# A change to a kernel

A Trainium2 kernel in raw Bass. Each change is traced through the code before it is run; then its result is given, and at the end why.

## The inputs

From the reference program:

~~~python
D_MODEL = 1024
BATCH = 1
SEQ = 256
DEPTH = 4
N_MIXERS = 3
EXPAND = 2
D_INNER = EXPAND * D_MODEL
CONF_KERNEL = 31
SHORT_KERNEL = 3
FOX_HEADS = 16
FOX_HEAD_DIM = D_INNER // FOX_HEADS
Q_BLOCK = 128
NORM_EPS = 1e-6
N_A = (DEPTH + 2) // 3
N_B = (DEPTH + 1) // 3
N_C = DEPTH // 3
DEPTH_2 = 1
HEAD_DIM = 64
REL_BUCKETS = 32
REL_MAX_DIST = 2048
A_HEADS = 8
A_IDX_HEADS = 4
A_IDX_DIM = 64
A_TOPK_MAX = 256
B_HEADS = 8
B_KV_HEADS = 2
B_GROUP = B_HEADS // B_KV_HEADS
B_CMP_LEN = 32
B_CMP_STRIDE = 16
B_SEL_LEN = 64
B_SEL_TOPK_MAX = 16
B_WINDOW = 512
B_Q_BLOCK = 64
C_GROUPS = ((128, 1), (512, 4), (2048, 16))
C_HEADS_PER_GROUP = 4
C_HEADS = C_HEADS_PER_GROUP * len(C_GROUPS)
C_PAD = 2048
REL_HEADS = A_HEADS + B_HEADS + C_HEADS
D_FF = ((8 * D_MODEL + 3 * 256 - 1) // (3 * 256)) * 256
IN_TOTAL = sum(IN_SIZES)
_gather_rows = jax.vmap(lambda a, i: a[i])
_drawn_inputs = setup_inputs
def setup_inputs(seed=0):
    out = dict(first_inputs(seed))
    for name, value in second_inputs(seed + 1).items():
        if name != "x":
            out[name + "_2"] = value
    return out
def setup_inputs(seed=0):
    import zlib
    import numpy as np
    out = dict(_drawn_inputs(seed))
    spreads = {}
    factors = {'a_conv_b': 3.17,
     'a_ln_b': 5.69,
     'b_q_norm': 3.242,
     'b_k_norm': 3.532,
     'qk_norm_g_2': 2.785}
    for name, (base, spread) in spreads.items():
        noise = np.random.default_rng([zlib.crc32(name.encode()), seed]).standard_normal(out[name].shape)
        drawn = base * np.exp(spread * noise) if base else spread * noise
        out[name] = jnp.asarray(drawn.astype(out[name].dtype))
    for name, factor in factors.items():
        out[name] = (out[name] * factor).astype(out[name].dtype)
    return out
~~~

## The kernel

This version passes the check below. Parts that the changes do not touch are left out, as marked.

~~~python
from contextlib import ExitStack
import numpy as np
import concourse.bass as bass
from concourse import mybir
F32 = mybir.dt.float32
F32R = mybir.dt.float32r
ALU = mybir.AluOpType
ACT = mybir.ActivationFunctionType
AX = mybir.AxisListType.X
P = 128
S = 256
TB = S // P
# ... lines 13 to 78 left out
def program(nc, t, out):
    ctx = ExitStack()
    with ctx:
# ... lines 82 to 88 left out
        def sem(name):
            return ctx.enter_context(nc.semaphore(name))
# ... lines 91 to 121 left out
        def mixt(i):
            if i < 8:
                return sqb[:, i:i + 2, :]
            if i < 20:
                return wide[:, (8 + i) * S:(10 + i) * S].rearrange("p (k t) -> p k t", t=S)
            return qk_tiles[:, i - 4:i - 2, :]
# ... lines 128 to 294 left out
                q = n_hi[h] - 1
                if q >= HALVES:
                    act.wait_ge(half_done, splits[q - HALVES] + 1)
                nc.scalar.copy(piece(whi, h)[:, :, 0:n], src).then_inc(hi_done, 1)
        def lo_to(eng, engine, at, mine, done, h_last):
            while at[0] <= min(h_last, len(halves) - 1):
                h = at[0]
                u, src, k, n, dve = halves[h]
                if is_split(h) and dve == mine:
                    eng.wait_ge(hi_done, n_hi[h])
                    engine.tensor_tensor(piece(wlo, h)[:, :, 0:n], src, piece(whi, h)[:, :, 0:n].bitcast(F32),
                                         ALU.subtract).then_inc(done, 1)
                at[0] += 1
        def lo_dve_to(dve, h_last):
            lo_to(dve, nc.vector, dve_at, True, lo_dve, h_last)
        def lo_pool_to(pool, h_last):
            lo_to(pool, nc.gpsimd, pool_at, False, lo_pool, h_last)
        groups = []
        def group(free):
            groups.append(free)
            return len(groups) - 1
        def take_bank(pe, g):
            if g >= 2:
                wait(pe, *groups[g - 2])
            return bank[g % 2]
        NPH = 6
        def plan_out(w, nk, dve="all", late="all"):
            return [(kb, g, unit_in(w[kb * D:(kb + 1) * D, :], [(2 * g * P, 2 * P)], late if kb else dve))
                    for kb in range(nk // KD) for g in range(4)]
        def plan_out_ffn(w):
            return [[(k0, unit_rows(w, k0, min(4, KF - k0), d * 512, 512, 2)) for k0 in range(0, KF, 4)] for d in range(2)]
        u_done, sg_done, sz_done = sem("u_done"), sem("sg_done"), sem("sz_done")
        tmp_done, tap_done, conv_done = sem("tmp_done"), sem("tap_done"), sem("conv_done")
        raw_done, m0_done, shift_done = sem("raw_done"), sem("m0_done"), sem("shift_done")
        mean_done, sqd_done, sqm_done = sem("mean_done"), sem("sqd_done"), sem("sqm_done")
        var_done, dc_done = sem("var_done"), sem("dc_done")
        lstd_done, dn_done, act_done = sem("lstd_done"), sem("dn_done"), sem("act_done")
        pad_done, pool_sum = sem("pad_done"), sem("pool_sum")
        def plan_conf(ph, j):
            w = t["a_w_in"][j]
            n = {"ph": ph, "j": j}
            n["vg"], n["z"] = [], []
            def z_group(i):
                free = group((sz_done, j * 8 + i + 1)) if i in (2, 5, 6, 7) else None
                n["z"].append((free, unit_in(w, [(2 * E + i * 2 * P, 2 * P)], plain=True)))
            for c in range(KE):
                n["vg"].append((group((u_done, j * KE + c + 1)), unit_in(w, [(c * P, P), (E + c * P, P)], True, plain=(ph == 0 or c > 0))))
                if c in (10, 14):
                    z_group((10, 14).index(c))
            for i in range(2, 8):
                z_group(i)
            n["out"] = plan_out(t["a_w_out"][j], KE)
            return n
        f_raw, f_sq, f_ss, f_std, f_rr = sem("f_raw"), sem("f_sq"), sem("f_ss"), sem("f_std"), sem("f_rr")
        f_rb, f_n, f_c, f_e = sem("f_rb"), sem("f_n"), sem("f_c"), sem("f_e")
        f_bk, f_ev = sem("f_bk"), sem("f_ev")
        FOX_PAIRS = [("z", 0), ("v", 0), ("v", 1), ("z", 1), ("v", 2), ("z", 2), ("v", 3), ("z", 3)]
        def evicted(kind, h):
            return (f_ev, 2 * FOX_PAIRS.index((kind, h // 4)) + 2)
        def plan_fox(ph):
            w = t["b_w_in"][0]
            n = {"ph": ph}
            n["f"] = unit_in(w, [(4 * E, FH)], ALL)
            n["qk"] = [[unit_rows(w, 2 * i, 2, (G % 2) * E + G // 2 * 8 * P, 8 * P, 1) for i in range(4)] for G in range(4)]
            n["slots"] = []
            for s, (kind, i) in enumerate(FOX_PAIRS):
                c0 = (3 if kind == "z" else 2) * E + i * 4 * P
                n["slots"] += [(kind, i, s, a, unit_rows(w, 4 * a, 4, c0, 4 * P, 2)) for a in range(2)]
            n["obank"] = (0, 1, 2, 3)
            n["out"] = plan_out(t["b_w_out"][0], KE, True, True)
            return n
        c_cg, c_cu, c_sz = sem("c_cg"), sem("c_cu"), sem("c_sz")
        def plan_short(ph):
            w = t["c_w_in"][0]
            n = {"ph": ph, "uc": [], "bz": []}
            for c in range(KE):
                n["uc"].append((group((c_cu, c + 1)), unit_in(w, [(c * P, P), (2 * E + c * P, P)], ALL)))
                n["bz"].append((group((y_raw, 32 + c + 1)), unit_in(w, [(E + c * P, P), (3 * E + c * P, P)], ALL)))
            n["out"] = plan_out(t["c_w_out"][0], KE)
            return n
# ... lines 375 to 381 stand in the diff
            w = t["w_in_2"][0]
            kv = [OFF_KV + 128 * i for i in range(6)]
            order = [("raw", [(OFF_AK, HD), (OFF_IK, HD)]),
                     ("raw", [(OFF_IQ, 2 * P)])]
            order += [("raw", [(i * 2 * P, 2 * P)]) for i in range(2)]
            order += [("nat", [(OFF_AV, HD), (kv[3], P), (OFF_IW, IDX_H), (OFF_BG, 3 * B_H)]),
                      ("cmp", [(kv[0], P), (kv[1], P)])]
            order += [("raw", [(OFF_BQ + i * 2 * P, 2 * P)]) for i in range(2)]
            order += [("keys", [(kv[2], P), (kv[4], P)])]
            order += [("raw", [(OFF_CQ + i * 2 * P, 2 * P)]) for i in range(3)]
            order += [("raw", [(OFF_CK + i * 2 * P, 2 * P)]) for i in range(3)]
            order += [("nat", [(kv[5], P)])] + [("nat", [(OFF_CV + i * 2 * P, 2 * P)]) for i in range(3)]
            n = {"ph": ph, "in": []}
            for i, (kind, segments) in enumerate(order):
                u = (unit_rows(w, 0, KD, segments[0][0], 2 * P, 4, False) if i in NAT_SPLIT
                     else unit_in(w, segments, i < 6 and ALL, plain=(kind == "nat")))
                n["in"].append((kind, group((m_ev, i + 1) if i < 4 else (m_raw, i - 3)), u))
            n["mix"] = [(group((m_mix, 8 * i + 2 * d + 2)), unit_in(w, [(OFF_MIX + br * D + d * 2 * P, 2 * P)], ALL if br == 0 else True))
                        for i, br in enumerate((2, 1, 0)) for d in range(4)]
            n["br"] = []
            for name, nk, y0, l0 in (("c", 2, 8, (12, 13)), ("b", 4, 10, (14, 15, 20, 21)), ("a", 4, 14, (8, 9, 10, 11))):
                ys = [(y0 + k) % KE for k in range(nk)]
                per = HALF // (nk * 2 * P)
                us = [unit_block(t[f"w_branch_{name}_2"][0], nk, c0, ALL if name == "c" or (name, c0) == ("b", 0) else True) for c0 in range(0, D, UNIT // nk)]
                at = [h for u in us for h in (first_half[u], first_half[u] + 1)]
                for d in range(4):
                    n["br"].append((at[d // per], d % per * 2 * P, d % per == per - 1, list(zip(ys, l0))))
            n["out"] = plan_out(t["w_out_2"][0], KD)
            n["by_k"] = True
            return n
        h_silu = sem("h_silu")
        def plan_ffn(ph):
            w = t["w_ffn_in_2"][0]
            n = {"ph": ph}
            n["gu"] = [(group((y_raw, 64 + i + 1)), unit_in(w, [(i * P, P), (FF + i * P, P)], ALL)) for i in range(KF)]
            n["out"] = plan_out_ffn(t["w_ffn_out_2"][0])
            return n
        conf0 = plan_conf(0, 0)
        fox = plan_fox(1)
        short = plan_short(2)
        conf1 = plan_conf(3, 1)
        mixers = plan_mixers(4)
        ffn = plan_ffn(5)
        GAIN = [0, 2, 3, 1, 4, 5]
        rms_bank = [bank[7 if ph in (0, 2) else 3 if ph == 1 else 2] for ph in range(NPH)]
        def rms_square(act, ph, g):
            act.wait_ge(x_done, 4 * ph + g + 1)
            nc.scalar.activation(sqb[:, 2 * g:2 * g + 2, :], xT[:, 2 * g:2 * g + 2, :], ACT.Square).then_inc(sq_done, 1)
        sq_folded = sem("sq_folded")
        def rms_fold(dve, ph, i):
            dve.wait_ge(sq_done, 4 * ph + i + 2)
            wait(dve, sq_folded, 2 * ph - 1 if i else 0)
            nc.vector.tensor_tensor(sqb[:, 0:2, :], sqb[:, 0:2, :], sqb[:, 2 * i + 2:2 * i + 4, :], ALU.add).then_inc(sq_folded, 1)
        RAW = (1, 2, 3, 4, 5)
        RESPLIT = (1, 2, 4, 5)
        RAW_USED = {2: 0, 4: 3, 5: 6}
        RAW_EV = {1: 0, 2: 1, 3: 4, 5: 5}
        def raw_high(act, ph, g):
            act.wait_ge(x_done, 4 * ph + g + 1)
            for k in (2 * g, 2 * g + 1):
                nc.scalar.activation(xh[:, k, :], xT[:, k, :], ACT.Identity, scale=norm_g(GAIN[ph], k)).then_inc(rh_done, 1)
        def raw_low(dve, ph, g):
            for k in (2 * g, 2 * g + 1):
                dve.wait_ge(rh_done, KD * RAW.index(ph) + k + 1)
                nc.vector.scalar_tensor_tensor(xl[:, k, :], xT[:, k, :], norm_g(GAIN[ph], k), xh[:, k, :].bitcast(F32),
                                               ALU.mult, ALU.subtract).then_inc(rl_done, 1)
        def rr_both():
            return rr[:, 0:S].unsqueeze(1).to_broadcast((P, 2, S))
        def gain_copy(act):
            act.wait_ge(gain_tr, 1)
            nc.scalar.copy(cols[:, 0:16], bank[4][:, 0:16]).then_inc(rows_copied, 1)
        def early_rows_copy(act):
            act.wait_ge(set_done, 1)
            nc.scalar.copy(cols[:, 88:184], bank[5][:, 0:96]).then_inc(rows_copied, 1)
            act.wait_ge(set_done, 2)
            nc.scalar.copy(convw[:, 0:496], bank[6][:, 0:496]).then_inc(rows_copied, 1)
        def late_rows_copy(act):
            act.wait_ge(set_done, 3)
            nc.scalar.copy(cols[:, 16:88], bank[6][:, 16:88])
            nc.scalar.copy(cols[:, 184:232], bank[6][:, 184:232]).then_inc(rows_copied, 1)
# ... lines 462 to 511 left out
        def first_norm_dve(dve):
# ... lines 513 to 518 left out
            nc.vector.tensor_tensor(x_total, x_part[:, 0, :], x_part[:, 1, :], ALU.add).then_inc(ss_done, 1)
# ... lines 520 to 667 left out
        def wide_add(dve, m, to, copied, added):
            for i, o in enumerate(wide_banks(m)):
                dve.wait_ge(copied, 2 * m + i + 1)
                nc.vector.tensor_tensor(to[:, i * S:(i + 1) * S], o[:, 0:S], to[:, i * S:(i + 1) * S], ALU.add).then_inc(added, 1)
# ... lines 672 to 761 left out
        def out_dve(dve, n):
            end = n["out"][-1][0]
            for kb, g, u in n["out"]:
                if kb < end or g < 3:
                    dve_ahead(dve, u)
                if kb == end:
# ... lines 768 to 772 left out
                    nc.vector.tensor_tensor(xT[:, 2 * g:2 * g + 2, :], out_bank(n, g)[:, :].rearrange("p (a t) -> p a t", t=S),
                                            xT[:, 2 * g:2 * g + 2, :], ALU.add).then_inc(x_done, 1)
# ... lines 775 to 782 left out
        def out_dve_ffn(dve, n):
            for d in range(2):
                for _, u in n["out"][d]:
                    dve_ahead(dve, u)
                for tb in range(TB):
# ... lines 788 to 791 left out
                    for c in range(2):
                        cs = slice(d * 512 + c * S, d * 512 + (c + 1) * S)
                        nc.vector.tensor_tensor(xnat[:, tb, cs], bank[4 + 2 * d + tb][:, c * S:(c + 1) * S], xnat[:, tb, cs],
                                                ALU.add).then_inc(set_dve, 1)
# ... lines 796 to 910 left out
        def conf_pool(pool, n):
            j = n["j"]
            lo_pool_to(pool, last(n["vg"][0][1]))
            for c in range(KE):
                first = (j * KE + c) * TAPS_POOL
                for i in range(2, TAPS_POOL):
                    if i == TAPS_POOL // 2 and c + 1 < KE:
                        lo_pool_to(pool, ahead(n["vg"][c + 1][1]))
# ... lines 919 to 928 left out
                    nc.gpsimd.tensor_tensor(to, a, tmp[:, (first + i) % 4, :], ALU.add)\
                        .then_inc(tap_done, 3 if i == 3 else 1)
                pool.wait_ge(tap_done, first + TAPS_POOL)
                nc.gpsimd.tensor_tensor(accp[:, c % 2, 0, :], accp[:, c % 2, 0, :], accp[:, c % 2, 1, :], ALU.add).then_inc(pool_sum, 1)
            for c in range(KE):
                if c in OUT_BESIDE:
                    lo_pool_to(pool, last(n["out"][OUT_BESIDE[c]][2]))
# ... lines 936 to 938 left out
            lo_pool_to(pool, last(n["out"][-1][2]))
        def conf_dve(dve, n):
# ... lines 941 to 962 left out
            def join(gi):
                cs = TILE_GROUPS[gi]
                for a, c in enumerate(cs):
# ... lines 966 to 968 left out
                    if len(cs) == 2:
                        nc.vector.tensor_tensor(yb[:, c, :], acc[gi % 2][:, a, :], accp[:, c % 2, 0, :], ALU.add).then_inc(done, 1)
                        continue
                    chain(dve, nc.vector.tensor_tensor(yb[:, c, :], acc[gi % 2][:, 0, :], accp[:, c % 2, 0, :], ALU.add))
                    dve.wait_ge(step, ended[gi][1])
                    nc.vector.tensor_tensor(yb[:, c, :], acc[gi % 2][:, 1, :], yb[:, c, :], ALU.add).then_inc(done, 1)
            def shifted(c):
                dve.wait_ge(raw_done, 3 * j + c + 1)
                nc.vector.tensor_tensor(yb[:, c, :], yb[:, c, :], shift, ALU.add).then_inc(conv_done, 1)
            gated(0)
            dve.wait_ge(rows_copied, 3)
            for gi, cs in enumerate(TILE_GROUPS):
# ... lines 981 to 988 left out
                for i in range(TAPS_DVE * len(cs)):
# ... lines 990 to 1007 left out
                    if prev[a] is None and c >= 3 and (pair or a == 1):
                        ins = nc.vector.scalar_tensor_tensor(to[:, a, :], src, w, shift, ALU.mult, ALU.add)
                    elif prev[a] is None:
                        ins = nc.vector.tensor_scalar(to[:, a, :], src, w, None, ALU.mult)
                    else:
                        dve.wait_ge(step, prev[a])
                        ins = nc.vector.scalar_tensor_tensor(to[:, a, :], src, w, to[:, a, :], ALU.mult, ALU.add)
# ... lines 1015 to 1029 left out
            chain(dve, nc.vector.tensor_reduce(l_sums, sums, AX, ALU.add))
# ... lines 1031 to 1042 left out
            def centre(q):
                nc.vector.tensor_tensor(yb[:, 2 * q:2 * q + 2, :], yb[:, 2 * q:2 * q + 2, :], both(3), ALU.add).then_inc(dc_done, 1)
# ... lines 1045 to 1164 left out
        def scores_dve(dve, A, j):
            job = A.jobs[j]
            r = j % 3
            for i, part in enumerate(job["parts"]):
# ... lines 1169 to 1174 left out
                for tb, (c0, c1) in enumerate(spans(part)):
                    bias = A.slot(p)[:, c0:c1] if "lay" in part else part["bias"](tb)
                    nc.vector.tensor_tensor_reduce(A.slot(p)[:, c0:c1], bank[2 + p % 2][:, c0:c1], bias, 1.0,
                                                   -3.0e38, ALU.add, ALU.max, mstat[:, r, 3 * tb + i:3 * tb + i + 1])\
# ... lines 1179 to 1214 left out
        def scores_pair_dve(dve, A, J, i):
            dve.wait_ge(A.s_ready, A.first[2 * J] + 2 * i + 2)
            wait(dve, A.nm_done, 2 * J)
            for a in range(2):
# ... lines 1219 to 1222 left out
                for tb, (c0, c1) in enumerate(spans(part)):
                    nc.vector.tensor_tensor_reduce(A.slot(p)[:, c0:c1], bank[2 + a][:, c0:c1], part["bias"](tb), 1.0,
                                                   -3.0e38, ALU.add, ALU.max, mstat[:, j % 3, 3 * tb + i:3 * tb + i + 1])\
# ... lines 1226 to 1240 left out
        def norm_dve(dve, A, j):
# ... lines 1242 to 1247 left out
            if job.get("joint"):
                chain(dve, nc.vector.tensor_reduce(jstat[:, r, 2:4], s, AX, ALU.add))
# ... lines 1250 to 1334 left out
        def lay_forget(at, tb, h):
            mask = cst[:, C_MASK + P:C_MASK + S] if tb == 0 else cst[:, C_MASK:C_MASK + S]
            return nc.vector.scalar_tensor_tensor(at, yb[:, h, 0:(tb + 1) * P], c_cols[:, tb * FH + h:tb * FH + h + 1], mask,
                                                  ALU.add, ALU.add)
# ... lines 1339 to 1439 left out
        def fox_dve(dve, n):
# ... lines 1441 to 1445 left out
            nc.vector.tensor_tensor(c_sel, ident[:, 0:64], ident[:, 64:P], ALU.add).then_inc(f_c, 1)
# ... lines 1447 to 1460 left out
            for G in range(4):
                for i, u in enumerate(n["qk"][G]):
# ... lines 1463 to 1465 left out
                    if (G, i) == (0, 1):
                        dve.wait_ge(f_e, 4)
                        chain(dve, nc.vector.scalar_tensor_tensor(cneg, fw[:, 0, :], 0.0, fw[:, 1, :], ALU.min, ALU.subtract))
                        nc.vector.tensor_tensor_scan(csum, ones[0:FH, 0:1].to_broadcast((FH, S)), cneg, 0.0, ALU.mult, ALU.add).then_inc(f_c, 1)
# ... lines 1470 to 1674 left out
        def short_dve(dve, n):
# ... lines 1676 to 1678 left out
            for c in range(KE):
# ... lines 1680 to 1698 left out
                for k in range(1, SHORT):
                    chain(dve, nc.vector.scalar_tensor_tensor(cac[:, c % 2, :], cup[:, c % 2, k:k + S], short_w(k, c),
                                                              cac[:, c % 2, :], ALU.mult, ALU.add))
# ... lines 1702 to 1732 left out
        NU = len(mixers["in"])
# ... lines 1734 to 1815 left out
        def mix_copy(act, n, f, a):
            u = n["mix"][f][1]
            act.wait_ge(half_done, hs(u)[a] + 1)
            nc.scalar.copy(mixt(2 * f)[:, a, :], mix_bank(n, f, a)[:, S:2 * S]).then_inc(mix_copied, 1)
        def mix_add(dve, n, f, a):
            dve.wait_ge(mix_copied, 2 * f + a + 1)
            nc.vector.tensor_tensor(mixt(2 * f)[:, a, :], mix_bank(n, f, a)[:, 0:S], mixt(2 * f)[:, a, :], ALU.add).then_inc(m_mix, 1)
# ... lines 1823 to 1852 left out
        def mixers_act(act, n):
# ... lines 1854 to 1970 left out
            def gates(p):
                nc.scalar.activation(mixt(2 * p), mixt(2 * p), ACT.Sigmoid).then_inc(mix_s, 1)
            act.wait_ge(m_mix, 24)
            for p, (h, _, _, _) in enumerate(n["br"]):
# ... lines 1975 to 1986 left out
        def mix_high(act, d2):
            act.wait_ge(mixed, d2 + 1)
            nc.scalar.copy(m_hl[:, 2 * d2:2 * d2 + 2, :], mixt(2 * (8 + d2))).then_inc(mh_done, 1)
        def mix_low(dve, d2):
            dve.wait_ge(mh_done, d2 + 1)
            nc.vector.tensor_tensor(m_hl[:, KD + 2 * d2:KD + 2 * d2 + 2, :], mixt(2 * (8 + d2)),
                                    m_hl[:, 2 * d2:2 * d2 + 2, :].bitcast(F32), ALU.subtract).then_inc(ml_done, 2)
        def mixers_dve(dve, n):
# ... lines 1995 to 2017 left out
            for q in range(2):
# ... lines 2019 to 2024 left out
                for g in range(B_G):
                    i = nc.vector.tensor_tensor(cblk[q][:, :, g, :].rearrange("p l n -> p n l"), src[g],
                                                pos.unsqueeze(1).to_broadcast((P, NCMP, LC)), ALU.add)
# ... lines 2028 to 2031 left out
            for m in range(8):
# ... lines 2033 to 2040 left out
                else:
                    nc.vector.scalar_tensor_tensor(at, rel4[:, m % 4, 0:w], vflat[:, tb, V_IW + h:V_IW + h + 1], at,
                                                   ALU.mult, ALU.add).then_inc(i_a, 1)
            dve.wait_ge(i_a, 8)
            for tb in range(TB):
                at = isc[:, 0:P] if tb == 0 else isc[:, P:3 * P]
                mk = cst[:, C_MASK + P:C_MASK + S] if tb == 0 else cst[:, C_MASK:C_MASK + S]
                nc.vector.tensor_tensor(at, at, mk, ALU.add).then_inc(i_a, 1)
# ... lines 2049 to 2055 left out
                    nc.vector.max(best[:, tb, :], at).then_inc(i_top, 1)
                    cnt += 1
                    done[tb] = cnt
                for tb in range(TB):
                    at = isc[:, 0:P] if tb == 0 else isc[:, P:3 * P]
                    wait(dve, i_top, done[tb])
                    nc.vector.match_replace(at, best[:, tb, :], at, -3.0e38).then_inc(i_top, 1)
                    cnt += 1
                    done[tb] = cnt
            dve.wait_ge(i_top, cnt)
            for tb in range(TB):
                at = slice(0, P) if tb == 0 else slice(P, 3 * P)
                nc.vector.tensor_scalar(amask[:, at], isc[:, at], -2.0e38, NEG, ALU.is_gt, ALU.mult).then_inc(i_m, 1)
            nc.vector.tensor_copy(ident_r, ident).then_inc(i_m, 1)
            dve.wait_ge(m_std, 1)
            nc.vector.reciprocal(rr[:, :], std[:, :]).then_inc(m_rr, 1)
            dve.wait_ge(m_std, 2)
            chain(dve, nc.vector.reciprocal(kstd, kstd))
            dve.wait_ge(k_c, 4)
            nc.vector.scalar_tensor_tensor(kcT, kraw, cols[:, QK2 + 3:QK2 + 4], kstd, ALU.mult, ALU.mult).then_inc(k_fin, 1)
            for i, (at, part, other) in enumerate(zip(mrr, (m_rows, m_low), (m_low, m_rows))):
                dve.wait_ge(m_hi, 3 + i)
                nc.vector.tensor_tensor(at[other, :], rr[part, :], at[part, :].bitcast(F32), ALU.subtract).then_inc(m_lo, 1)
            gain = {0: cols[:, QK2 + 1:QK2 + 2], AQ: gq[:, 1:2], BQ: gq[:, 2:3], KS: cols[:, QK2 + 3:QK2 + 4],
                    CQ: gq[:, 3:4], CK: cols[:, QK2 + 5:QK2 + 6]}
            def scale(m, q, b):
                dve.wait_ge(m_rb, m + 1)
                s0 = normed[q]
                gcol = gain[0 if s0 == 0 else AQ if s0 < BQ else BQ if s0 < KS else KS if s0 < CQ else CQ if s0 < CK else CK]
                wd = S if s0 == 0 else 2 * S
                flat = qk[:, s0, :, :].rearrange("p a t -> p (a t)")[:, 0:wd]
                nc.vector.scalar_tensor_tensor(flat, flat, gcol, b[:, 0:wd], ALU.mult, ALU.mult).then_inc(m_n, 1)
            order_q = EARLY + LATE
            for at in SPREAD:
                for m in SPREAD[at]:
                    scale(m, order_q[m], bank[2 + m % 4])
                if at >= NU:
                    lo_dve_to(dve, hs(n["mix"][1][1])[at - NU])
                    mix_add(dve, n, 0, at - NU)
                elif at == NU - 2:
                    lo_dve_to(dve, last(n["mix"][0][1]))
            lo_dve_to(dve, hs(n["mix"][2][1])[0])
            dve.wait_ge(g_s, 1)
            mix_add(dve, n, 1, 0)
            for J in range(NPAIR + 2):
                f = BEFORE + J
                three = J < NPAIR and len(jobs[2 * J]["parts"]) == 3
                if J < NPAIR:
                    scores_pair_dve(dve, AM, J, 0)
                else:
                    lo_dve_to(dve, n["br"][0][0] + 1 + J - NPAIR)
                if J <= NPAIR:
                    mix_add(dve, n, f - 1, 1)
                if 1 <= J <= NPAIR:
                    norm_dve(dve, AM, 2 * J - 2)
                if three:
                    scores_pair_dve(dve, AM, J, 1)
                elif J < NPAIR:
                    max_pair_dve(dve, AM, J)
                if J == 0:
                    lo_dve_to(dve, hs(n["mix"][f][1])[0] + 2)
                if 1 <= J <= NPAIR:
                    norm_dve(dve, AM, 2 * J - 1)
                if three:
                    scores_pair_dve(dve, AM, J, 2)
                    max_pair_dve(dve, AM, J)
                if J >= 2:
                    tile = J - 2
                    dve.wait_ge(AM.pv_done, AM.first[2 * J - 2])
                    nc.vector.tensor_copy(oT[:, tile, :], AM.o_bank(tile)[:, 0:S]).then_inc(AM.o_done, 1)
                if J < NPAIR:
                    lo_dve_to(dve, hs(n["mix"][f][1])[0] + 2)
                    mix_add(dve, n, f, 0)
                    lo_dve_to(dve, hs(n["mix"][f][1])[1] + 2)
                o_low(dve, J)
            o_low(dve, NPAIR + 2)
            for p, (h, _, _, _) in enumerate(n["br"]):
                lo_dve_to(dve, h + (3 if p < 8 else 2))
                dve.wait_ge(half_done, h + 1)
                dve.wait_ge(mix_s, p + 1)
# ... lines 2136 to 2145 stand in the diff
            mix_low(dve, 3)
            out_dve(dve, n)
        def bass_view(ap):
            got = []
            for g in range(B_G):
                a = ap[:, g, 0:S]
                got.append(bass.AP(tensor=a.tensor, offset=a.offset, ap=[list(a.ap[0]), [16, NCMP], [2, LC]]))
            return got
        def mixers_pe(pe, n):
            def sums(q):
                pe.wait_ge(m_sq, q + 1)
                c0 = C_E2 + 30 - 2 * (q // 4)
                nc.tensor.matmul(bank[7][32 * (q % 4):32 * (q % 4) + 32, :], cst[:, c0:c0 + 32], msq[q % 4],
                                 start=(q < 4), stop=(q >= NORMED - 4)).then_inc(m_ss, 1)
            def spreads(i):
                for m in SPREAD.get(i, ()):
                    if m == 0:
                        pe.wait_ge(m_lo, 2)
                        pe.wait_ge(m_hi, 4)
                    wait(pe, m_n, m - 3)
                    q = (EARLY + LATE)[m]
                    b = bank[2 + m % 4]
                    nc.tensor.matmul(b[:, :], sel[:, m_sel(q) * P:(m_sel(q) + 1) * P], mrr[q % 4 // 2], start=True, stop=True).then_inc(m_rb, 1)
            pend = []
            q = 0
            for i, (kind, g, u) in enumerate(n["in"]):
                if i < 4:
                    proj_raw(pe, g, u, n["ph"], i == 0, i == 3)
                elif kind == "nat":
                    if i == 4:
                        pe.wait_ge(xr_done, KD * n["ph"] + KD)
                    if i in NAT_SPLIT:
                        proj_N_split(pe, g, u)
                    else:
                        proj_N(pe, g, u)
                else:
                    proj_T(pe, g, u, i == 5, n["ph"])
                if len(pend) >= 4 or pend[-1:] == [NORMED - 1]:
                    for s in pend[0:4]:
                        sums(s)
                    del pend[0:4]
                spreads(i)
                for s in SLOTS.get(i, ()):
                    if s != 1:
                        pend.append(q)
                        q += 1
                if 4 <= i < 8:
                    if i == 4:
                        pe.wait_ge(m_ev, 2)
                    for m in range(2 * (i - 4), 2 * (i - 3)):
                        tb, h = divmod(m, IDX_H)
                        wait(pe, i_r, m - 1)
                        half = h % 2
                        mm = nc.tensor.matmul(bank[2 + m % 2][:, 0:P * (tb + 1)], IQ[64 * half:64 * half + 64, h // 2, tb * P:(tb + 1) * P],
                                              IK[64 * half:64 * half + 64, 0:P * (tb + 1)], start=True, stop=True)
                        mm.then_inc(i_s, 1)
                if i == 7:
                    pe.wait_ge(cmpw_loaded, 48)
                    pe.wait_ge(k_blk, 2)
                    for at, flat, w, n_out in ((bank[4], cmp_cols[0], cwk, P), (bank[5], cmp_cols[1], cwv, HD)):
                        for l in range(LC):
                            r0, m = 32 * (l % 4), 32 if l < LC - 1 else 30
                            mm = nc.tensor.matmul(at[r0:r0 + m, 0:n_out], flat[:, 30 * l:30 * l + m], w[:, l, :],
                                                  start=(l < 4), stop=(l >= LC - 4))
                        mm.then_inc(k_mm, 1)
                if i == 9:
                    pe.wait_ge(k_c, 2)
                    for q4 in range(4):
                        mm = nc.tensor.matmul(bank[4][:, P:P + 30], k_part, ident[:, 32 * q4:32 * q4 + 30], start=(q4 == 0), stop=(q4 == 3))
                    mm.then_inc(k_mm, 1)
                    for g2 in range(B_G):
                        c0 = g2 * NCMP
                        for q4 in range(4):
                            mm = nc.tensor.matmul(bank[5][0:NCMP, HD * (g2 + 1):HD * (g2 + 2)], ident[:, 32 * q4 + c0:32 * q4 + c0 + NCMP], v_part,
                                                  start=(q4 == 0), stop=(q4 == 3))
                    mm.then_inc(k_mm, 1)
                if i == 11:
                    pe.wait_ge(k_c, 4)
                    nc.tensor.matmul(bank[4][:, 64:94], blk64, ksq, start=True, stop=True).then_inc(k_mm, 1)
            while pend:
# ... lines 2226 to 2230 left out
            def branch(p):
                h, c, ends, tiles = n["br"][p]
# ... lines 2233 to 2241 left out
                else:
                    pe.wait_ge(br_used, p - 7)
# ... lines 2244 to 2324 left out
                    wide_add(dve, i - 3, src, h_copied, h_added)
                    y_low(dve, n["y0"] + i - 1, y_lo[:, i - 1, :], h_lo[:, i - 1, :])
                    dve.wait_ge(h_added, 2 * (i - 3) + 2)
                dve.wait_ge(h_silu, i + 1)
                nc.vector.tensor_tensor(y_slot(dve, n["y0"] + i), src[:, S:2 * S], sg[:, i % 2, :], ALU.mult).then_inc(y_raw, 1)
                if 1 <= i < 3:
                    y_low(dve, n["y0"] + i - 1, y_lo[:, i - 1, :], h_lo[:, i - 1, :])
            y_low(dve, n["y0"] + KF - 1, y_lo[:, KF - 1, :], h_lo[:, KF - 1, :])
            out_dve_ffn(dve, n)
        def ffn_pe(pe, n):
            for i, (g, u) in enumerate(n["gu"]):
                if i < 3:
                    proj_raw(pe, g, u, n["ph"], i == 0, i == 2)
                    continue
                if i < 5:
                    pe.wait_ge(y_raw, n["y0"] + i - 1)
                else:
                    pe.wait_ge(h_added, 2 * (i - 4))
                proj_wide(pe, i - 3, u, i == 3, n["ph"])
                if i in NAT_AT_GU:
                    m = NAT_AT_GU.index(i)
                    pe.wait_ge(x_done, 4 * n["ph"] + 4)
                    for k in range(4):
                        mm = nc.tensor.transpose(bank[4 + m][:, k * P:(k + 1) * P], xT[:, m // 2 * 4 + k, m % 2 * P:(m % 2 + 1) * P], ident)
                    mm.then_inc(xnat_tr, 1)
            out_pe_ffn(pe, n)
        row_src = [("a_norm", 0, 0, 16), ("b_norm", 0, 16, 8), ("c_norm", 0, 24, 8), ("norm1_g_2", 0, 32, 8), ("norm2_g_2", 0, 40, 8)]
        block = ctx.enter_context(nc.Block())
        @block.sync
        def _(sp):
            def load(dst, src, done):
                sp.dma_start(dst, src).then_inc(done, 16)
            xv = t["x"][0].rearrange("(b p) d -> p b d", p=P)
            flat = t["a_conv_w"].rearrange("j a (k p) -> (j a k) p", p=P)
            def taps_load(i, done):
                load(rows[0:124, 3 + i, :], flat[124 * i:124 * i + 124, :], done)
            def early_load():
                for i, name in enumerate(("a_conv_b", "a_ln_g", "a_ln_b")):
                    load(rows[32 * i:32 * i + 32, 1, :], t[name].rearrange("a (k p) -> (a k) p", p=P), early_rows_loaded)
                for i in range(4):
                    taps_load(i, early_rows_loaded)
            def late_load():
                for name, r, r0, nr in row_src[1:]:
                    load(rows[r0:r0 + nr, r, :], t[name].rearrange("a (k p) -> (a k) p", p=P), late_rows_loaded)
                load(rows[48:49, 0, :], t["b_q_norm"], late_rows_loaded)
                load(rows[49:50, 0, :], t["b_k_norm"], late_rows_loaded)
                for i in range(2):
                    load(rows[50:56, 0, i * HD:(i + 1) * HD], t["qk_norm_g_2"][0], late_rows_loaded)
                load(rows[56:88, 0, :], t["nsa_cmp_pos_2"][0].rearrange("w (l q) d -> (w l) (q d)", q=2), late_rows_loaded)
                load(rows[0:48, 2, :], t["c_conv_w"][0].rearrange("a (k p) -> (a k) p", p=P), late_rows_loaded)
                for i in range(4, 8):
                    taps_load(i, late_rows_loaded)
                load(hot, t["hot"], table_loaded)
                load(small[0:32, 224:224 + HEADS2], t["rel_bias_2"], table_loaded)
                load(cst[:, 2 * P:C_END], t["cst"][:, 2 * P:C_END], rest_loaded)
                load(fb, t["b_f_bias"].rearrange("a h -> h a"), rest_loaded)
            load(cst[:, 0:2 * P], t["cst"][:, 0:2 * P], ident_loaded)
            for i in range(2):
                load(xnat[:, :, i * D // 2:(i + 1) * D // 2], xv[:, :, i * D // 2:(i + 1) * D // 2], x_loaded[i])
            for u, (_, parts) in enumerate(units):
                if u >= RING:
                    h = last(u - RING)
                    if is_split(h):
                        sp.wait_ge(hi_done, n_hi[h])
                        wait(sp, lo_dve, n_dve(h))
                        wait(sp, lo_pool, n_hi[h] - n_dve(h))
                    else:
                        sp.wait_ge(half_done, h + 1)
                if u == 1:
                    early_load()
                if u == 2:
                    late_load()
                for nk, at, width, src in parts:
                    sp.dma_start(raw(u, nk)[:, :, at:at + width], src).then_inc(first_landed if (u, at) == (0, 0) else unit_loaded[u % RING], 16)
        @block.gpsimd
        def _(pool):
            nc.gpsimd.memset(eps, EPS).then_inc(set_pool, 1)
            pool.wait_ge(set_pool, 1)
            nc.gpsimd.memset(small[32:33, 224:224 + HEADS2], 1.0).then_inc(set_pool, 1)
            pool.wait_ge(set_pool, 2)
# ... lines 2405 to 2410 stand in the diff
            conf_pe(pe, conf0)
            fox_pe(pe, fox)
            short_pe(pe, short)
            conf_pe(pe, conf1)
            mixers_pe(pe, mixers)
            ffn_pe(pe, ffn)
        @block.vector
        def _(dve):
            conf_dve(dve, conf0)
            fox_dve(dve, fox)
            short_dve(dve, short)
            conf_dve(dve, conf1)
            mixers_dve(dve, mixers)
            ffn_dve(dve, ffn)
        @block.scalar
        def _(act):
            name, r, r0, nr = row_src[0]
            act.dma_start(rows[r0:r0 + nr, r, :], t[name].rearrange("a (k p) -> (a k) p", p=P)).then_inc(gain_loaded, 16)
            act.wait_ge(set_pool, 1)
            conf_act(act, conf0)
            fox_act(act, fox)
            short_act(act, short)
            conf_act(act, conf1)
            mixers_act(act, mixers)
            ffn_act(act, ffn)
            ov = out[0].rearrange("(b p) d -> p b d", p=P)
            for i in range(8):
                d, tb, c = i // 4, i // 2 % 2, i % 2
                cs = slice(d * 512 + c * S, d * 512 + (c + 1) * S)
                act.wait_ge(set_dve, i + 1)
                act.dma_start(ov[:, tb, cs], xnat[:, tb, cs]).then_inc(out_stored, 16)
            act.wait_ge(out_stored, 128)
_INS = ["x", "a_norm", "a_w_in", "a_conv_w", "a_conv_b", "a_ln_g", "a_ln_b", "a_w_out", "b_norm", "b_w_in", "b_f_bias",
        "b_q_norm", "b_k_norm", "b_w_out", "c_norm", "c_w_in", "c_conv_w", "c_w_out", "norm1_g_2", "norm2_g_2",
        "w_in_2", "qk_norm_g_2", "nsa_cmp_pos_2", "nsa_cmp_w_2", "w_branch_a_2", "w_branch_b_2", "w_branch_c_2",
        "w_out_2", "w_ffn_in_2", "w_ffn_out_2", "rel_bias_2"]
def kernel(**inputs):
    import numpy as _np
    import concourse.bacc as _bacc
    from concourse import mybir as _mybir
    from concourse.bass_utils import run_bass_kernel_spmd as _run
    nc = _bacc.Bacc("TRN2", target_bir_lowering=False, num_devices=1)
    arrays, args = {}, {}
    cst, hot, sel = constants()
    given = [(name, _np.ascontiguousarray(inputs[name])) for name in _INS] + [("cst", cst), ("hot", hot), ("sel", sel)]
    for name, a in given:
        arrays[f"in_{name}_dram"] = a
        args[name] = nc.dram_tensor(f"in_{name}_dram", a.shape, _mybir.dt.from_np(a.dtype), kind="ExternalInput").ap()
    out = nc.dram_tensor("out_0_dram", (1, S, D), F32, kind="ExternalOutput").ap()
    program(nc, args, out)
    r = _run(nc, [arrays], core_ids=[0])
    return r.results[0]["out_0_dram"]
~~~

## The check

Each version is built for the chip and then run in the instruction-level simulator with its race detector on. The run must end, and the outputs must be finite and agree with the reference within bounds. A version can fail by a data race, a semaphore race, a deadlock, NaN or inf, wrong values, a read of memory that it has not written, or a refusal by the build. The simulator fills memory that was never written with NaN and refuses most reads of bytes that still belong to an earlier tile. The race detector takes semaphore waits and drains, with what follows from them, as order. Queue order serves between TensorE's matmuls and transposes, except in the row-tile case below; on another engine it does not order a compute instruction's write after an earlier compute instruction's read, whatever the distance. It also counts as data races, when nothing orders them, two engines on one PSUM bank and 32-partition quadrant, reads included; two matmuls from different row tiles of one tiling mode into one bank and quadrant; and two Pool instructions in which different Q7 cores both read or both write the same 16 partitions, the cores being counted from each operand's start partition. A wait on an engine's compute instruction covers its earlier compute instructions. Most reads of SBUF or PSUM bytes last written under another tensor's name are refused, padding included.

## Change 1, to the kernel above

~~~diff
--- before.py
+++ after.py
@@ -375,7 +375,8 @@
         m_raw, m_sq, m_ss, m_std, m_rr = sem("m_raw"), sem("m_sq"), sem("m_ss"), sem("m_std"), sem("m_rr")
         m_rb, m_n, m_mix = sem("m_rb"), sem("m_n"), sem("m_mix")
         m_hi, m_lo, m_ev = sem("m_hi"), sem("m_lo"), sem("m_ev")
-        br_used, br_sum, mix_s, mixed = sem("br_used"), sem("br_sum"), sem("mix_s"), sem("mixed")
+        br_used, mix_s, mixed = sem("br_used"), sem("mix_s"), sem("mixed")
+        br_sum = [sem(f"br_sum{i}") for i in range(4)]
         oh_done, ol_done, mh_done, ml_done = sem("oh_done"), sem("ol_done"), sem("mh_done"), sem("ml_done")
         NAT_SPLIT = (16, 17, 18)
         def plan_mixers(ph):
@@ -2136,10 +2137,8 @@
                 gt = mixt(2 * p)
                 nc.vector.tensor_tensor(gt, gt, br_bank(p)[:, :].rearrange("p (a t) -> p a t", t=S), ALU.mult).then_inc(br_used, 1)
                 dve.wait_ge(br_used, p + 1)
-                if 4 <= p < 8:
-                    nc.vector.tensor_tensor(gt, gt, mixt(2 * (p - 4)), ALU.add).then_inc(br_sum, 1)
                 if p >= 8:
-                    dve.wait_ge(br_sum, p - 7)
+                    dve.wait_ge(br_sum[p - 8], 16)
                     nc.vector.tensor_tensor(gt, gt, mixt(2 * (p - 4)), ALU.add).then_inc(mixed, 1)
                 if p >= 9:
                     mix_low(dve, p - 9)
@@ -2405,6 +2404,12 @@
             conf_pool(pool, conf0)
             lo_pool_to(pool, last(short["out"][-1][2]))
             conf_pool(pool, conf1)
+            lo_pool_to(pool, mixers["br"][-1][0])
+            for p in range(4, 8):
+                pool.wait_ge(br_used, p + 1)
+                pool.dma_start(mixt(2 * p), mixt(2 * (p - 4)), accum_op=ALU.add).then_inc(br_sum[p - 4], 16)
+            for p in range(4):
+                pool.wait_ge(br_sum[p], 16)
             lo_pool_to(pool, len(halves) - 1)
         @block.tensor
         def _(pe):
~~~

### Trace

1. The diff, in order.
 - Semaphores: the single `br_sum` becomes four, `br_sum[0..3]`, a net gain of three.
 - `mixers_dve`: for p = 4..7 the VectorE add of `mixt(2 * (p - 4))` into `mixt(2 * p)` goes. For p = 8..11 the wait becomes `br_sum[p - 8]` at 16.
 - Pool stream: after `conf_pool(pool, conf1)` come low parts up to `mixers["br"][-1][0]`, then four accumulating DMAs for p = 4..7, each after `br_used` p + 1, then four waits, then the old final `lo_pool_to`.

2. Addresses. `mixt(i)` gives `sqb[:, i:i + 2, :]` for i < 8, so the sources for p = 4, 5, 6, 7 are mixt(0), (2), (4), (6), that is sqb rows 0-1, 2-3, 4-5, 6-7. The destinations mixt(8), (10), (12), (14) are `wide` columns 16S:18S, 18S:20S, 20S:22S and 22S:24S. Each is (128, 2, 256), so the shapes agree. Source and destination do not overlap, and no two DMAs share destination bytes. Every partition step is in dim 0, and both later dims stay inside the row.

3. Is the operation legal on this queue? The Trainium skill's DMA page puts accumulate during DMA on SWDGE only, and the DMA is issued from `pool`. Neither side is PSUM. A dtype cast would also be allowed there. `sqb` and `wide` go into VectorE adds without the `.bitcast(F32)` that the split tensors such as `xh` and `m_hl` receive, so both read as plain fp32. The access is legal.

4. Is the source ready? At p = 4 Pool waits for `br_used` 5. VectorE increments it once per trip in `nc.vector.tensor_tensor(gt, gt, br_bank(p)...)`, and each trip waits for its own count before going on. Count 5 therefore covers the write of mixt(8) in trip 4 and of mixt(0) in trip 0. At p = 7, count 8 covers mixt(14) and mixt(6). The Sigmoid writes by ScalarE precede through `dve.wait_ge(mix_s, p + 1)`. Both operands are written under their own names.

5. Does anything touch those bytes while a DMA is in flight? VectorE trips 5..8 write mixt(10), (12), (14), (16), each a different tile from the one in flight. Trip 5 writes mixt(10) before count 6, and only then is the DMA on mixt(10) issued. Trip 8 reads `mixt(2 * (p - 4))` = mixt(8) after `br_sum[0]` reaches 16; trip 9 reads mixt(10) after `br_sum[1]`; trip 11 reads mixt(14) after `br_sum[3]`. p - 8 on the reading side and p - 4 on the issuing side name the same index for the same tile: tile 2*4 goes with index 0, tile 2*7 with index 3. The pairs match.

6. Can an increment from another DMA satisfy a wait? The DMA page warns about two DMAs in flight on one semaphore. Here each has its own, incremented once by 16 and waited for at the full 16. An accumulate's read-modify-write also has no second writer to lose to, since step 5 found none. No semaphore race follows.

7. Are later overwrites of sqb and `wide` ordered? The phase 5 `rms_square` writes sqb after `x_done` 21 or more. Those increments come from `out_dve(dve, n)`, which VectorE reaches only after trip 11 and thus after all four `br_sum` waits. The ffn use of `wide` comes later still. The sources of the four DMAs are read before their completion, so both the reads and the writes are covered.

8. Arithmetic. Before: trip p formed gt = gate*branch, then added the gated tile p - 4, and trip p + 4 added that sum. Now the DMA adds the same fp32 tile. The final sum at p = 8 is c + b + a as before, with no term dropped or doubled.

9. Deadlock question: Pool must finish its low parts up to the half of p = 11 before it issues the first DMA, while VectorE stops at p = 8 until that DMA lands. What does that Pool work need? It needs `hi_done` for Pool's own halves in that range, the last of them the half of p = 10. ScalarE's copy needs the landed data and `half_done` of the half that is HALVES splits back. TensorE takes branches with `pe.wait_ge(br_used, p - 7)` from p = 8 on: 1, 2, 3 and 4 for p = 8..11. VectorE supplies up to 9 before it blocks, because the multiply of trip 8 stands before the `br_sum` wait. TensorE is thus not held by banks on any branch.

10. Low parts by VectorE: before trip 7 it runs to h + 3, before trip 8 to h + 2. With a 2048-element unit taken as 8 by 256, the `a` branch has one half per d, so trip 8 reaches the half of p = 10. The half of p = 11 belongs to trip 9. Pool does not need VectorE's low parts for its own subtraction, which takes only `hi_done` and, through slot reuse, an older half. That older half is at or before p = 10 with any HALVES of at least one, and VectorE has done its share of it. The TensorE path stays open.

11. ScalarE must copy the high part of the p = 10 half before it blocks on `mixed` 1 in `mix_high`. Its loop body, lines 1975 to 1986, is left out, so this order is not visible. VectorE needs the high part of the p = 11 half at the head of trip 9, before `mixed` 2 and `mix_low(dve, 0)`, so an order with both copies before `mix_high(0)` fits the printed schedule. Nothing printed shows a cycle.

12. Is Pool's later work delayed into a cycle? After the DMAs, Pool waits for four completions that depend only on `br_used` 8. The later halves are then split; VectorE trips 8 to 11 need none of the low parts that Pool makes after the DMAs. `lo_pool_to` keeps its position in `pool_at`, so the final call resumes without repeating. This closes.

13. Other users of `br_sum`: the printed code has none but the changed ones. Three more semaphores is small growth; the total cannot be formed from the printed lines.

14. Weighing: the riskiest new access is the DMA read-modify-write of mixt(8) beside VectorE's trips 5 to 8. It is closed by `pool.wait_ge(br_used, p + 1)` before and `dve.wait_ge(br_sum[p - 8], 16)` after. What remains is the unseen ScalarE order of step 11, which would be a deadlock. The forecast is that the version passes.

Verdict before the run: it passes the check (chance of passing: 77 in 100).

### Result

The version passed the check. It also gave the right result on a Trainium2 chip.

## Why change 1 passed

A near version deadlocked:

~~~text
DeadlockException: Deadlock detected!
simulate(): machine quiescent with 54 timeline(s) still parked — deadlock:
  core 0 I-10345: parked on SemWait { wait: SyncWait { sync_type: semaphore, id: 115, ant_name: Some("lo_dve"), wait_mode: sem_ge_imm, wait_value: Some(186), wait_reg: None }, receive_overhead_ns: 29 }
  core 0 I-10362
~~~

From that version to this one:

~~~diff
--- before.py
+++ after.py
@@ -2405,5 +2405,5 @@
             lo_pool_to(pool, last(short["out"][-1][2]))
             conf_pool(pool, conf1)
-            lo_pool_to(pool, len(halves) - 1)
+            lo_pool_to(pool, mixers["br"][-1][0])
             for p in range(4, 8):
                 pool.wait_ge(br_used, p + 1)
@@ -2411,4 +2411,5 @@
             for p in range(4):
                 pool.wait_ge(br_sum[p], 16)
+            lo_pool_to(pool, len(halves) - 1)
         @block.tensor
         def _(pe):
~~~

The easiest place to break is where Pool's in-order stream meets VectorE's new wait. VectorE stops in trip 8 at `dve.wait_ge(br_sum[p - 8], 16)` until Pool's first accumulating DMA lands, so nothing Pool does before that DMA may need later VectorE work.

`lo_pool_to(pool, mixers["br"][-1][0])` keeps this right. It stops at the half of p = 11. VectorE has by then done its low parts up to the half of p = 10, through `lo_dve_to(dve, h + (3 if p < 8 else 2))`, and its multiplies bring `br_used` to 9, above the 8 that the last DMA needs.

The near version ran `lo_pool_to(pool, len(halves) - 1)` first. That covers the later output and ffn halves, whose high parts need ring slots. Slots are freed only after `wait(sp, lo_dve, n_dve(h))` or after TensorE consumes the half. VectorE, held at `br_sum`, makes no more low parts. The message shows a wait for `lo_dve` 186 parked, which fits. The waiting engine is not named, so SyncE or TensorE is only likely.

The data are ordered too: `pool.wait_ge(br_used, p + 1)` precedes each DMA, and each has its own semaphore, waited for at the full 16. The rule on the full 16 comes from the Trainium skill's DMA page; the cycle comes from the code and the message.

The trace in hindsight. Steps 9 and 10 decided it: Pool's work before the DMAs goes no further than the half of p = 11, and VectorE supplies `br_used` 9 and low parts to the half of p = 10 before it blocks. Steps 4 to 6 close the data order. 

Step 10 took the unit size from shapes, since HALF and UNIT are not printed. Step 11 rested on left-out ScalarE lines; the pass settles that their order makes no cycle. Step 7's later use of `wide` also rested on left-out lines, and the check found no race there. The chip run separately gave the right result. The trace did not examine placing all low parts before the DMAs, the fault of the near version.

To carry over. When work moves to another in-order engine and the old engine waits for it, list everything queued ahead of it there and check that none needs, even through ring-slot reuse, progress the waiting engine makes only after its wait.
